# A change to a kernel

A Trainium2 kernel in raw Bass. Each change is traced through the code before it is run; then its result is given, and at the end why.

## The inputs

From the reference program:

~~~python
D_MODEL = 1024
BATCH = 1
SEQ = 256
DEPTH = 2
GRID_W = 64
CTX_LEN = 256
EPS = 1e-6
D_FF = 2816
LRU_WIDTH = 512
LRU_HEADS = 8
LRU_HEAD_DIM = LRU_WIDTH // LRU_HEADS
CONV_WIDTH = 4
CONV_LEFT = 2
RG_C = 8.0
MLP_GROUPS = 4
MLP_GROUP_DIM = 128
MLP_WIDTH = MLP_GROUPS * MLP_GROUP_DIM
CHUNK = 128
ROWS_PER_CHUNK = CHUNK // GRID_W
MIX_WIDTH = LRU_WIDTH + MLP_WIDTH
IN_PROJ_WIDTH = 2 * LRU_WIDTH + 2 * MLP_WIDTH
N_MOD = 9
kernel_name = "hybrid_rglru_chunkmlp_macaron_dit"
_drawn_inputs = setup_inputs
def setup_inputs(seed: int = 0) -> dict:
    key = jax.random.key(seed)
    ks = jax.random.split(key, 32)
    f32 = jnp.float32
    def nrm(k, shape, s):
        return jax.random.normal(k, shape, f32) * s
    def gain(k, shape):
        return 1.0 + 0.02 * jax.random.normal(k, shape, f32)
    u = jax.random.uniform(ks[20], (DEPTH, 2, LRU_WIDTH), f32, minval=0.9, maxval=0.999)
    a0 = u ** (1.0 / RG_C)
    lru_lambda = jnp.log(a0) - jnp.log1p(-a0)
    return {
        "x": nrm(ks[0], (BATCH, SEQ, D_MODEL), 1.0),
        "c": nrm(ks[1], (BATCH, D_MODEL), 1.0),
        "ctx": nrm(ks[2], (BATCH, CTX_LEN, D_MODEL), 1.0),
        "c_ctx": nrm(ks[3], (D_MODEL,), 1.0),
        "w_ada": nrm(ks[4], (DEPTH, D_MODEL, N_MOD * D_MODEL), 0.5 * D_MODEL ** -0.5),
        "b_ada": nrm(ks[5], (DEPTH, N_MOD * D_MODEL), 0.02),
        "ffn1_norm_g": gain(ks[6], (DEPTH, D_MODEL)),
        "ffn1_w_in": nrm(ks[7], (DEPTH, D_MODEL, 2 * D_FF), D_MODEL ** -0.5),
        "ffn1_w_out": nrm(ks[8], (DEPTH, D_FF, D_MODEL), D_FF ** -0.5),
        "mix_norm_g": gain(ks[9], (DEPTH, D_MODEL)),
        "w_in_mix": nrm(ks[10], (DEPTH, D_MODEL, IN_PROJ_WIDTH), D_MODEL ** -0.5),
        "lru_conv_w": nrm(ks[11], (DEPTH, CONV_WIDTH, LRU_WIDTH), CONV_WIDTH ** -0.5),
        "lru_conv_b": nrm(ks[12], (DEPTH, LRU_WIDTH), 0.02),
        "lru_w_r": nrm(ks[13], (DEPTH, 2, LRU_HEADS, LRU_HEAD_DIM, LRU_HEAD_DIM), LRU_HEAD_DIM ** -0.5),
        "lru_b_r": nrm(ks[14], (DEPTH, 2, LRU_WIDTH), 0.02),
        "lru_w_i": nrm(ks[15], (DEPTH, 2, LRU_HEADS, LRU_HEAD_DIM, LRU_HEAD_DIM), LRU_HEAD_DIM ** -0.5),
        "lru_b_i": nrm(ks[16], (DEPTH, 2, LRU_WIDTH), 0.02),
        "lru_lambda": lru_lambda,
        "sgu_norm_g": gain(ks[17], (DEPTH, MLP_WIDTH)),
        "sgu_w": nrm(ks[18], (DEPTH, MLP_GROUPS, CHUNK, CHUNK), CHUNK ** -0.5),
        "sgu_b": nrm(ks[19], (DEPTH, MLP_GROUPS, CHUNK), 0.02),
        "w_out_mix": nrm(ks[21], (DEPTH, MIX_WIDTH, D_MODEL), MIX_WIDTH ** -0.5),
        "ffn2_norm_g": gain(ks[22], (DEPTH, D_MODEL)),
        "ffn2_w_in": nrm(ks[23], (DEPTH, D_MODEL, 2 * D_FF), D_MODEL ** -0.5),
        "ffn2_w_out": nrm(ks[24], (DEPTH, D_FF, D_MODEL), D_FF ** -0.5),
        "final_norm_g": gain(ks[25], (D_MODEL,)),
    }
def setup_inputs(seed=0):
    import zlib
    import numpy as np
    out = dict(_drawn_inputs(seed))
    spreads = {}
    factors = {'ffn1_norm_g': 8.0,
     'mix_norm_g': 3.915,
     'lru_b_r': 37.353,
     'lru_b_i': 32.555,
     'sgu_norm_g': 8.0,
     'sgu_b': 8.0,
     'ffn2_norm_g': 8.0,
     'final_norm_g': 7.949,
     'lru_conv_b': 3.174}
    for name, (base, spread) in spreads.items():
        noise = np.random.default_rng([zlib.crc32(name.encode()), seed]).standard_normal(out[name].shape)
        drawn = base * np.exp(spread * noise) if base else spread * noise
        out[name] = __import__('jax').numpy.asarray(drawn.astype(out[name].dtype))
    for name, factor in factors.items():
        out[name] = (out[name] * factor).astype(out[name].dtype)
    return out
~~~

## The kernel

This version passes the check below. Parts that the changes do not touch are left out, as marked.

~~~python
from contextlib import ExitStack
import numpy as np
import concourse.bass as bass
from concourse import mybir
F32 = mybir.dt.float32
F32R = mybir.dt.float32r
ACT = mybir.ActivationFunctionType
ALU = mybir.AluOpType
AX_X = mybir.AxisListType.X
P = 128
D = 1024
KD = D // P
SEQ = 256
T = 512
DFF = 2816
KF = DFF // P
DEPTH = 2
LT = 4
NMOD = 9
EPS = 1e-6
RING = 4
SLOT = 8 * P
UP_SLOTS = 2 * KF
DOWN_SLOTS = 24
IN_SLOTS = 16
# ... lines 26 to 38 stand in the diff
C_CONV = C_GAIN + (DEPTH * 3 + 1) * KD
C_BR = C_CONV + DEPTH * 5 * LT
C_BI = C_BR + DEPTH * 2 * LT
C_LAM = C_BI + DEPTH * 2 * LT
# ... lines 43 to 67 stand in the diff
    with ExitStack() as ctx:
        def sb(name, shape, dt=F32, scope=ctx):
            return scope.enter_context(nc.sbuf_tensor(name, shape, dt))
# ... lines 71 to 83 stand in the diff
        n_shift = sb("n_shift", [P, DEPTH * 3, KD, 2])
        gates = sb("gates", [P, DEPTH * 3, KD, 2])
        par = sb("par", [P, N_PAR])
        c_cols = sb("c_cols", [P, KD, 32])
        ident = sb("ident", [P, P])
        ones = sb("ones", [P, P])
        lam_t = sb("lam_t", [P, 6, DEPTH * 2 * LT])
        half_b = sb("half_b", [P, 2, DEPTH * 2 * LT])
        tok = sb("tok", [P, 4])
        tokr = sb("tokr", [P, 4])
# ... lines 94 to 104 stand in the diff
        l_a = sb("l_a", [P, 4, T])
        y_lru = sb("y_lru", [P, LT, T])
# ... lines 107 to 112 stand in the diff
        bank = [ctx.enter_context(nc.psum_tensor(f"bank{i}", [P, 512], F32)) for i in range(8)]
        pa, po, p_ada, p_misc = bank[0:4], bank[4:6], bank[6], bank[7]
# ... lines 115 to 122 stand in the diff
        silu_ready, hid_ready = sem("silu_ready"), sem("hid_ready")
        hid_hi_ready, hid_lo_ready = sem("hid_hi_ready"), sem("hid_lo_ready")
        res_ready, sq_ready, sqsum_ready = sem("res_ready"), sem("sq_ready"), sem("sqsum_ready")
        ss_done, var_ready, rstd_ready = sem("ss_done"), sem("var_ready"), sem("rstd_ready")
        diag_ready, bcast_done = sem("diag_ready"), sem("bcast_done")
        zt_ready, z_hi_ready, z_ready = sem("zt_ready"), sem("z_hi_ready"), sem("z_ready")
        copy_ready, xc_ready, gate_mm = sem("copy_ready"), sem("xc_ready"), sem("gate_mm")
        ti_ready, exp_ready, bx_ready = sem("ti_ready"), sem("exp_ready"), sem("bx_ready")
        a_ready, sqrt_ready, scan_ready, m_ready = sem("a_ready"), sem("sqrt_ready"), sem("scan_ready"), sem("m_ready")
        gelu_ready, vvar_ready, vrstd_ready = sem("gelu_ready"), sem("vvar_ready"), sem("vrstd_ready")
        vn_ready, spatial_mm, zz_ready = sem("vn_ready"), sem("spatial_mm"), sem("zz_ready")
        y_ready, y_hi_ready = sem("y_ready"), sem("y_hi_ready")
        y_lo_dve, y_lo_pool = sem("y_lo_dve"), sem("y_lo_pool")
        lam_ready, bd_zero = sem("lam_ready"), sem("bd_zero")
        block = ctx.enter_context(nc.Block())
        HID0 = 2
        HID_LO0 = 1
# ... lines 140 to 144 left out
        def _(sp):
            def slot_dma(s, r):
                if isinstance(s, int) and s >= SLOTS:
                    return
                if not isinstance(s, int) or s >= RING:
# ... lines 150 to 169 stand in the diff
                    with sp.Fori(0, n - peel) as i:
# ... lines 171 to 206 stand in the diff
            sp.wait_ge(out_done, 16 * KD)
        @block.tensor
        def _(pe):
            def product(bank_ap, blk, r, rhs_hi, rhs_lo, start, stop):
                c = slice(blk * P, (blk + 1) * P)
# ... lines 212 to 245 stand in the diff
                    pe.wait_ge(const_ready, 1)
                pe.wait_ge(sqsum_ready, 6 * (n + 1))
                pe.wait_ge(res_ready, HID0 + KD * n)
                for src in (2, 1):
                    if src == 1:
                        pe.wait_ge(sq_ready, KD * (n + 1))
                    for m in range(w // P):
# ... lines 253 to 284 stand in the diff
                with pe.Fori(0, 2) as i:
                    for dd in range(4):
                        for part, n_blk in enumerate((8, 8, 6)):
                            q = 3 * dd + part
                            pe.wait_ge(lo_ready, at["slot"] + 1 + i * 12 + q)
                            if part == 0:
                                pe.wait_ge(res_ready, HID0 - 1 + at["tile"] + i * 4 + dd)
                            for b in range(n_blk):
                                k = 8 * part + b
                                if dd == 0 and k in (0, KF - 2, KF - 1):
                                    pe.wait_ge(hid_lo_ready, HID_LO0 + at["ffn"] * KF + max(k + 1, KF - 2))
# ... lines 296 to 303 stand in the diff
                wl = SEQ if l == DEPTH - 1 else T
                for q in range(IN_SLOTS):
                    pe.wait_ge(lo_ready, at["slot"] + q + 1)
# ... lines 307 to 326 left out
                    else:
                        dst = pa[t] if kind == 3 else po[t % 2]
                        for k in range(KD):
# ... lines 330 to 344 stand in the diff
                            m = pe.matmul(dst[:], bd[:, kind_ * 8 + d_ * 4 + t_, :], xc[:, t_, :], start=True, stop=True)
                        m.then_inc(gate_mm, 1)
                    if q >= 12:
# ... lines 348 to 352 left out
                        dst = (p_ada, p_misc)[g % 2]
# ... lines 354 to 357 left out
            def out_stage(l):
                at = AT[l, "out"]
                w = SEQ if l == DEPTH - 1 else T
                with pe.Fori(0, 2) as i:
                    for q in range(4):
                        pe.wait_ge(lo_ready, at["slot"] + 1 + i * 4 + q)
                        pe.wait_ge(res_ready, HID0 - 1 + at["tile"] + i * 4 + q)
                        if q < 2:
                            pe.wait_ge(copy_ready, 8 * (l + 1))
                        for k in range(KD):
                            if q == 0:
# ... lines 369 to 381 stand in the diff
                norm(3 * l + 1)
                in_stage(l)
                out_stage(l)
# ... lines 385 to 389 left out
        def _(act):
# ... lines 391 to 408 left out
            def norm(n):
                if n == 3 * DEPTH:
                    return
                w = dft(n)
                for k in range(KD):
                    act.wait_ge(zt_ready, KD * n + k + 1)
                    act.activation(z_hi[:, k, 0:w], scr[:, k % 3, 0:w], ACT.Copy).then_inc(z_hi_ready, 1)
# ... lines 416 to 513 left out
        def _(dve):
            chain = [0]
            def link(ins):
                chain[0] += 1
                ins.then_inc(dve_chain, 1)
                dve.wait_ge(dve_chain, chain[0])
            def split_lo(s, r):
                if isinstance(s, int) and s >= SLOTS:
# ... lines 522 to 537 stand in the diff
                for s in range(streams(w)):
                    c = slice(s * SEQ, (s + 1) * SEQ)
                    m = dve.scalar_tensor_tensor(res[:, d, c], po[d % 2][:, c], gates[:, 3 * l + norm_i, d, s:s + 1],
                                                 res[:, d, c], ALU.mult, ALU.add)
                m.then_inc(res_ready, 1)
            def norm(n):
                w = dft(n)
                m4 = w // P
                dve.wait_ge(ss_done, n + 1)
                dve.tensor_scalar(tok[:, 0:m4], po[0][:, 0:m4], 1.0 / D, EPS, ALU.mult, ALU.add).then_inc(var_ready, 1)
                dve.wait_ge(rstd_ready, n + 1)
                dve.tensor_tensor(scr[:, 0, 0:w].rearrange("p (m j) -> p m j", j=P),
# ... lines 550 to 555 stand in the diff
                    if n == 3 * DEPTH:
                        link(dve.tensor_tensor(scr[:, k % 3, 0:w], res[:, k, 0:w], po[1][:, 0:w], ALU.mult))
                        g = C_GAIN + n * KD + k
                        dve.tensor_scalar(res[:, k, 0:w], scr[:, k % 3, 0:w], par[:, g:g + 1], None, ALU.mult).then_inc(zt_ready, 1)
                        continue
                    if k >= 3:
                        dve.wait_ge(z_ready, KD * n + k - 2)
                    link(dve.tensor_tensor(scr[:, k % 3, 0:w], res[:, k, 0:w], po[1][:, 0:w], ALU.mult))
                    for s in range(streams(w)):
                        c = slice(s * SEQ, (s + 1) * SEQ)
# ... lines 566 to 600 stand in the diff
                for q in range(DOWN_SLOTS):
                    dve.wait_ge(slot_done, at["slot"] + q + 1)
# ... lines 603 to 612 stand in the diff
                c = C_CONV + l * 5 * LT + t
                link(dve.tensor_scalar(o, xpad[:, t % 2, :, 0:SEQ], par[:, c:c + 1], par[:, c + 4 * LT:c + 4 * LT + 1],
# ... lines 615 to 628 left out
            def scans(l, t):
# ... lines 630 to 643 left out
                dve.tensor_tensor(y_lru[:, t, :], l_bx[:, r0, :], l_bx[:, r0 + 1, :], ALU.add).then_inc(scan_ready, 1)
            def in_stage(l):
                at = AT[l, "in"]
                wl = SEQ if l == DEPTH - 1 else T
                m4 = wl // P
                for q in range(IN_SLOTS):
                    dve.wait_ge(slot_done, at["slot"] + q + 1)
                    s = at["slot"] + q + 4
                    dve.wait_ge(raw_in[q % 4], 16 * (s // RING + 1))
                    dve.tensor_copy(w_hi[:, q % 4, :], raw[:, q % 4, :]).then_inc(hi_ready, 1)
# ... lines 654 to 659 stand in the diff
                        for m_ in range(m4):
                            m = dve.bn_stats(bn6[:, m_, :], pa[m_][:])
# ... lines 662 to 704 left out
            def softplus():
# ... lines 706 to 722 left out
                dve.tensor_scalar(half_b[:, 1, :], par[:, C_BI:C_BI + DEPTH * 2 * LT], 0.5, None, ALU.mult).then_inc(lam_ready, 1)
            dve.memset(mhalf[:], -0.5).then_inc(hid_ready, HID0)
            dve.memset(bn2[:], 0.0).then_inc(res_ready, HID0)
# ... lines 726 to 737 stand in the diff
                norm(3 * l + 1)
                in_stage(l)
# ... lines 740 to 745 left out
        def _(pool):
            chain = [0]
            def link(ins):
                chain[0] += 1
                ins.then_inc(pool_chain, 1)
                pool.wait_ge(pool_chain, chain[0])
            def bias_of(l, m):
                c = C_BADA + (l * NMOD + m) * KD
# ... lines 754 to 761 stand in the diff
                g = C_GAIN + n * KD
                pool.tensor_tensor(n_gain[:, n, :, :], n_gain[:, n, :, :],
# ... lines 764 to 771 stand in the diff
            def norm(n):
                w = dft(n)
                m4 = w // P
                for d in range(1, 7):
                    pool.wait_ge(sq_ready, KD * n + d + 1)
# ... lines 777 to 788 stand in the diff
                                       ALU.subtract).then_inc(z_ready, 1)
            def in_stage(l):
                wl = SEQ if l == DEPTH - 1 else T
                for u in range(8):
# ... lines 793 to 796 left out
                    pool.tensor_tensor(l_bx[:, r, :], l_bx[:, r, :], xc[:, u // 2, :], ALU.mult).then_inc(bx_ready, 1)
# ... lines 798 to 800 left out
                    if u == 3:
                        pool.wait_ge(vvar_ready, l + 1)
                        m4 = wl // P
                        link(pool.tensor_scalar(tok[:, 0:m4], bn2[:, 0:m4, 1], EPS, None, ALU.add))
                        pool.tensor_tensor(tokr[:, 0:m4], tok[:, 0:m4], mhalf[:, 0:m4], ALU.pow).then_inc(vrstd_ready, 1)
                for k in range(1, KD, 2):
                    pool.wait_ge(y_hi_ready, 8 * l + k + 1)
                    src = y_lru if k < 4 else y_sgu
                    pool.tensor_tensor(z_lo[:, k, 0:wl], src[:, k % 4, 0:wl], z_hi[:, k, 0:wl].bitcast(F32),
                                       ALU.subtract).then_inc(y_lo_pool, 1)
            def zero_blocks(l):
                pool.wait_ge(slot_done, AT[l, "in"]["slot"])
# ... lines 813 to 817 left out
            pool.affine_select(out=ident[:], in_=ident[:], compare_op=ALU.not_equal, fill=1.0, base=0,
                               pattern=[[-1, P]], channel_multiplier=1).then_inc(const_ready, 1)
# ... lines 820 to 844 stand in the diff
    def columns(w):
        n = w.shape[1] // P
        return w.reshape(KD, P, n, P).transpose(2, 1, 0, 3).reshape(n, P, SLOT)
    for f in range(2):
        up = w_in[f].reshape(KD, P, 2, KF, P).transpose(3, 2, 1, 0, 4).reshape(UP_SLOTS, P, SLOT)
        down = np.zeros((KD, P, 24, P), w_out[f].dtype)
        down[:, :, :KF] = w_out[f].reshape(KF, P, KD, P).transpose(2, 1, 0, 3)
        down = down.reshape(KD, P, 3, SLOT).transpose(0, 2, 1, 3).reshape(DOWN_SLOTS, P, SLOT)
# ... lines 853 to 862 left out
def kernel(**inputs):
# ... lines 864 to 866 left out
    x_t = np.concatenate([t["x"][0], t["ctx"][0]], axis=0).T.reshape(KD, P, T).transpose(1, 0, 2)
    cvec = np.stack([t["c"][0].reshape(KD, P), t["c_ctx"].reshape(KD, P)], axis=1)
    gains = np.stack([t["ffn1_norm_g"], t["mix_norm_g"], t["ffn2_norm_g"]], axis=1)
    conv = np.concatenate([t["lru_conv_w"], t["lru_conv_b"][:, None]], axis=1)
    params = np.concatenate([_columns(a) for a in (
# ... lines 872 to 885 stand in the diff
    nc = bacc.Bacc("TRN2", target_bir_lowering=False, num_devices=1)
    args = [nc.dram_tensor(k, v.shape, F32, kind="ExternalInput").ap() for k, v in arrays.items()]
# ... lines 888 to 891 left out
~~~

## The check

Each version is built for the chip and then run in the instruction-level simulator with its race detector on. The run must end, and the outputs must be finite and agree with the reference within bounds. A version can fail by a data race, a semaphore race, a deadlock, NaN or inf, wrong values, a read of memory that it has not written, or a refusal by the build. The simulator fills memory that was never written with NaN and refuses most reads of bytes that still belong to an earlier tile.

## Change 1, to the kernel above

~~~diff
--- before.py
+++ after.py
@@ -26,13 +26,13 @@
 OUT_SLOTS = 8
 LAYER_SLOTS = 2 * (UP_SLOTS + DOWN_SLOTS) + IN_SLOTS + OUT_SLOTS
 SLOTS = DEPTH * LAYER_SLOTS
-CHUNKS = DEPTH * NMOD * 2
-LAYER_CHUNKS = NMOD * 2
-UNITS = 4 * CHUNKS
+ADA_ORDER = [(0, 0), (0, 1), (0, 2), (0, 3), (0, 4), (0, 7), (0, 5), (0, 6), (0, 8), (1, 0), (1, 1),
+             (1, 2), (1, 3), (1, 4), (1, 7), (1, 5), (1, 6), (1, 8)]
+assert sorted(ADA_ORDER) == [(l, m) for l in range(DEPTH) for m in range(NMOD)]
+HEAD_MODS = 2
+RING_MODS = {(0, 0): 4, (0, 1): 1, (1, 0): 2, (1, 1): 0}
+GAP_MODS = {1: 2, 2: 2, 3: 2, 4: 2, 5: 1}
 ADA_RING = 2
-HEAD_CHUNKS = 4
-UP_ADA = {(0, 0): 11, (0, 1): 11, (1, 0): 4, (1, 1): 0}
-DOWN_ADA = {(0, 0): 6, (0, 1): 0, (1, 0): 0, (1, 1): 0}
 C_CVEC = 0
 C_BADA = C_CVEC + KD * 2
 C_GAIN = C_BADA + DEPTH * NMOD * KD
@@ -43,25 +43,31 @@
 C_SGU = C_LAM + DEPTH * 2 * LT
 N_PAR = C_SGU + DEPTH * LT
 def schedule():
-    at, slot, chunk, ffn, tile = {}, 0, HEAD_CHUNKS, 0, 0
+    at, slot, mod, ring, pre, ffn, tile = {}, 0, HEAD_MODS, 0, HEAD_MODS, 0, 0
     for l in range(DEPTH):
-        for part in ("ffn0", "mix", "ffn1"):
+        for i, part in enumerate(("ffn0", "mix", "ffn1")):
+            n = 3 * l + i
+            at["norm", n] = dict(mod=mod, pre=pre, mods=GAP_MODS.get(n, 0))
+            mod += GAP_MODS.get(n, 0)
+            pre += GAP_MODS.get(n, 0)
             if part == "mix":
-                at[l, "in"] = dict(slot=slot, chunk=chunk)
+                at[l, "in"] = dict(slot=slot)
                 slot += IN_SLOTS
                 at[l, "out"] = dict(slot=slot, tile=tile)
                 slot += OUT_SLOTS
             else:
                 f = int(part[3])
-                at[l, "up", f] = dict(slot=slot, chunk=chunk, ffn=ffn, ada=UP_ADA[l, f])
+                mods = RING_MODS[l, f]
+                at[l, "up", f] = dict(slot=slot, mod=mod, ring=ring, ffn=ffn, mods=mods)
                 slot += UP_SLOTS
-                chunk += UP_ADA[l, f]
-                at[l, "down", f] = dict(slot=slot, chunk=chunk, ffn=ffn, tile=tile, ada=DOWN_ADA[l, f])
+                mod += mods
+                ring += mods
+                at[l, "down", f] = dict(slot=slot, ffn=ffn, tile=tile)
                 slot += DOWN_SLOTS
-                chunk += DOWN_ADA[l, f]
                 ffn += 1
             tile += KD
-    assert slot == SLOTS and chunk == CHUNKS
+    at["norm", 3 * DEPTH] = dict(mods=0)
+    assert slot == SLOTS and mod == len(ADA_ORDER)
     return at
 AT = schedule()
 def build(nc, x_t, params, ada_w, weights, gate_w, sgu_w, sgu_b, out):
@@ -71,13 +77,15 @@
         def sem(name):
             return ctx.enter_context(nc.semaphore(name))
         res = sb("res", [P, KD, T])
+        with ExitStack() as ada_scope:
+            ada_z = sb("ada_z", [P, KD, SLOT], F32, ada_scope)
         z_hi = sb("z_hi", [P, KD, T], F32R)
         z_lo = sb("z_lo", [P, KD, T], F32R)
         raw = sb("raw", [P, RING, SLOT])
         w_hi = sb("w_hi", [P, RING, SLOT], F32R)
         w_lo = sb("w_lo", [P, RING, SLOT], F32R)
-        ada_raw = sb("ada_raw", [P, ADA_RING, 4, 256])
-        ada_rows = sb("ada_rows", [P, 512])
+        ada_raw = sb("ada_raw", [P, ADA_RING, SLOT])
+        ada_turned = sb("ada_turned", [P, KD, 32])
         scr = sb("scr", [P, 3, T])
         mods = sb("mods", [P, DEPTH * NMOD * KD, 2])
         n_gain = sb("n_gain", [P, DEPTH * 3, KD, 2])
@@ -94,11 +102,11 @@
         mhalf = sb("mhalf", [P, 4])
         bn6 = sb("bn6", [P, 4, 6])
         bn2 = sb("bn2", [P, 4, 2])
+        with ExitStack() as ada_scope:
+            ada_pre = sb("ada_pre", [P, 2 * KD, SLOT], F32, ada_scope)
         with ExitStack() as ffn_scope:
             h_hi = sb("h_hi", [P, KF, T], F32R, ffn_scope)
             h_lo = sb("h_lo", [P, KF, T], F32R, ffn_scope)
-        xpad = sb("xpad", [P, 2, 2, SEQ + 3])
-        xc = sb("xc", [P, LT, T])
         l_s = sb("l_s", [P, 4, T])
         l_q = sb("l_q", [P, 4, T])
         l_bx = sb("l_bx", [P, 4, T])
@@ -107,6 +115,8 @@
         gl = sb("gl", [P, LT, T])
         v_n = sb("v_n", [P, 4, 512])
         y_sgu = sb("y_sgu", [P, LT, T])
+        xpad = sb("xpad", [P, 2, 2, SEQ + 3])
+        xc = sb("xc", [P, LT, T])
         bd = sb("bd", [P, 16, P])
         ws = sb("ws", [P, LT, P])
         bs = sb("bs", [P, LT, P])
@@ -115,8 +125,8 @@
         raw_in = [sem(f"raw_in{i}") for i in range(RING)]
         ada_in = [sem(f"ada_in{i}") for i in range(ADA_RING)]
         hi_ready, lo_ready, slot_done = sem("hi_ready"), sem("lo_ready"), sem("slot_done")
-        ada_used, rows_ready = sem("ada_used"), sem("rows_ready")
-        rows_turned, mods_ready = sem("rows_turned"), sem("mods_ready")
+        pre_in = [[sem(f"pre_in{m}_{i}") for i in range(4)] for m in range(2)]
+        ada_used, pre_done, mods_ready = sem("ada_used"), sem("pre_done"), sem("mods_ready")
         par_in, x_in, out_done, mix_in = sem("par_in"), sem("x_in"), sem("out_done"), sem("mix_in")
         const_ready, cvec_ready = sem("const_ready"), sem("cvec_ready")
         prepped, pool_chain, dve_chain, act_chain = sem("prepped"), sem("pool_chain"), sem("dve_chain"), sem("act_chain")
@@ -150,20 +160,34 @@
                     sp.wait_ge(lo_ready, s - (RING - 1))
                 src = weights[s] if isinstance(s, int) else weights[bass.ds(s, 1)].rearrange("a p n -> p (a n)")
                 sp.dma_start(raw[:, r, :], src).then_inc(raw_in[r], 16)
-            def unit_dma(u, r):
-                if isinstance(u, int) and u >= UNITS:
-                    return
-                if not isinstance(u, int) or u >= ADA_RING:
-                    sp.wait_ge(ada_used, u - (ADA_RING - 1))
+            def unit_dma(at, i, p):
+                if isinstance(i, int) and i == at["mods"] - 1 and p >= KD - ADA_RING:
+                    nxt = [a for a in ring_stages if a["ring"] > at["ring"]]
+                    if not nxt:
+                        return
+                    mod, p_ = nxt[0]["mod"], p - (KD - ADA_RING)
+                else:
+                    mod, p_ = at["mod"] + i, p + ADA_RING
+                r = p % ADA_RING
+                sp.wait_ge(ada_used, (at["ring"] + i) * KD + p + 1)
+                u = mod * KD + p_
                 src = ada_w[u] if isinstance(u, int) else ada_w[bass.ds(u, 1)].rearrange("a p n -> p (a n)")
-                sp.dma_start(ada_raw[:, r, :, :].rearrange("p a n -> p (a n)"), src).then_inc(ada_in[r], 16)
-            def stage(base, unit=None):
+                sp.dma_start(ada_raw[:, r, :], src).then_inc(ada_in[r], 16)
+            def pre_dma(dst, mod, m, pairs=range(4)):
+                for i in pairs:
+                    u = mod * KD + 2 * i
+                    sp.dma_start(dst[:, 2 * i:2 * i + 2, :],
+                                 ada_w[u:u + 2].rearrange("a p n -> p a n")).then_inc(pre_in[m][i], 16)
+            def stage(base):
                 def body(i):
                     for q in range(4):
                         slot_dma(base + 8 + i * 4 + q, q)
-                        if unit is not None and q < 2:
-                            unit_dma(unit + 2 + i * 4 + 2 * q, 0)
-                            unit_dma(unit + 3 + i * 4 + 2 * q, 1)
+                return body
+            def ring_mod(at):
+                def body(i):
+                    for p in range(KD):
+                        slot_dma(at["slot"] + 8 + i * KD + p, p % RING)
+                        unit_dma(at, i, p)
                 return body
             def run(body, n, peel):
                 if n - peel > 0:
@@ -171,36 +195,55 @@
                         body(i)
                 for i in range(n - peel, n):
                     body(i)
+            ring_stages = [AT[l, "up", f] for l in range(DEPTH) for f in range(2) if AT[l, "up", f]["mods"]]
             sp.dma_start(par[:], params).then_inc(par_in, 16)
-            unit_dma(0, 0)
-            unit_dma(1, 1)
             sp.dma_start(res[:], x_t).then_inc(x_in, 16)
-            for u in range(2, 4 * HEAD_CHUNKS + 2):
-                unit_dma(u, u % 2)
-                if u % 4 == 3:
-                    slot_dma(u // 4, u // 4)
+            pre_dma(ada_pre[:, 0:KD], 0, 0)
+            slot_dma(0, 0)
+            pre_dma(ada_pre[:, KD:2 * KD], 1, 1)
+            for s in range(1, RING):
+                slot_dma(s, s)
+            for r in range(ADA_RING):
+                sp.dma_start(ada_raw[:, r, :], ada_w[HEAD_MODS * KD + r]).then_inc(ada_in[r], 16)
             for s in range(RING, 8):
                 slot_dma(s, s % RING)
             for l in range(DEPTH):
                 for f in range(2):
                     up, down = AT[l, "up", f], AT[l, "down", f]
-                    n_ada = up["ada"]
-                    if n_ada:
-                        last = up["chunk"] + n_ada == CHUNKS
-                        run(stage(up["slot"], 4 * up["chunk"]), n_ada, 1 if last else 0)
-                    if n_ada < UP_SLOTS // 4:
-                        run(stage(up["slot"] + 4 * n_ada), UP_SLOTS // 4 - n_ada, 0)
+                    if up["mods"]:
+                        run(ring_mod(up), up["mods"], 1)
+                    run(stage(up["slot"] + KD * up["mods"]), (UP_SLOTS - KD * up["mods"]) // 4, 0)
                     final = l == DEPTH - 1 and f == 1
-                    run(stage(down["slot"], 4 * down["chunk"] if down["ada"] else None),
-                        DOWN_SLOTS // 4, 2 if final else 0)
+                    if final:
+                        run(stage(down["slot"]), DOWN_SLOTS // 4, 2)
+                        continue
+                    gap = AT["norm", 3 * l + 2 * f + 1]
+                    body = stage(down["slot"])
+                    for i in range(4):
+                        body(i)
+                        if i == 0:
+                            sp.wait_ge(slot_done, down["slot"])
+                        pre_dma(ada_z, gap["mod"], 1, (i,))
+                    with sp.Fori(4, DOWN_SLOTS // 4) as i:
+                        body(i)
+                    sp.wait_ge(slot_done, down["slot"] + DOWN_SLOTS)
+                    pre_dma(ada_pre[:, 0:KD], gap["mod"] + 1, 0)
                     if f == 0:
-                        sp.wait_ge(slot_done, AT[l, "in"]["slot"])
                         sp.wait_ge(bd_zero, l + 1)
                         for a in range(2):
                             sp.dma_start(bd[64 * a:64 * a + 64, :, 64 * a:64 * a + 64], gate_w[l, a]).then_inc(mix_in, 16)
                         sp.dma_start(ws[:], sgu_w[l]).then_inc(mix_in, 16)
                         sp.dma_start(bs[:], sgu_b[l].partition_broadcast(P)).then_inc(mix_in, 16)
-                        run(stage(AT[l, "in"]["slot"]), (IN_SLOTS + OUT_SLOTS) // 4, 0)
+                        body = stage(AT[l, "in"]["slot"])
+                        gap = AT["norm", 3 * l + 2]
+                        n_groups = (IN_SLOTS + OUT_SLOTS) // 4
+                        run(body, n_groups - 1, 0)
+                        sp.wait_ge(y_lo_dve, 4 * (l + 1))
+                        sp.wait_ge(y_lo_pool, 4 * (l + 1))
+                        pre_dma(ada_pre[:, KD:2 * KD], gap["mod"], 1)
+                        body(n_groups - 1)
+                        if gap["mods"] == 2:
+                            pre_dma(ada_pre[:, 0:KD], gap["mod"] + 1, 0)
             for k in range(KD):
                 sp.wait_ge(zt_ready, 6 * KD + k + 1)
                 sp.dma_start(out[k], res[:, k, 0:SEQ]).then_inc(out_done, 16)
@@ -212,34 +255,33 @@
                 pe.matmul(bank_ap, w_hi[:, r, c], rhs_hi, start=start, stop=False)
                 pe.matmul(bank_ap, w_hi[:, r, c], rhs_lo, start=False, stop=False)
                 return pe.matmul(bank_ap, w_lo[:, r, c], rhs_hi, start=False, stop=stop)
-            def ada_main(c, q):
-                if q == 0:
-                    if not isinstance(c, int) or c > 0:
-                        pe.wait_ge(rows_ready, c)
-                    if isinstance(c, int) and c == 0:
-                        pe.wait_ge(cvec_ready, 1)
-                pe.wait_ge(ada_in[q % 2], (c * 2 + q // 2 + 1) * 16)
-                half, kh = q // 2, q % 2
+            def ada_unit(dst, data, k):
+                w = data.rearrange("p (b j i) -> p b j i", b=KD, j=4)
                 for j in range(4):
-                    m = pe.matmul(p_ada[32 * j:32 * j + 32, half * 256:half * 256 + 256],
-                                  c_cols[:, kh * 4 + j, :], ada_raw[:, q % 2, j, :],
-                                  start=(kh == 0), stop=(kh == 1), tile_position=(0, 32 * j))
-                m.then_inc(ada_used, 1)
-            def ada_turn(c):
-                pe.wait_ge(rows_ready, c + 1)
-                if not isinstance(c, int) or c > 0:
-                    pe.wait_ge(mods_ready, c)
-                if isinstance(c, int) and c == 0:
-                    pe.wait_ge(const_ready, 1)
-                for q in range(4):
-                    m = pe.transpose(p_misc[:, q * P:(q + 1) * P], ada_rows[:, q * P:(q + 1) * P], ident[:])
-                m.then_inc(rows_turned, 1)
-            def ada_part(c, q):
-                if q < 2:
-                    ada_main(c, 2 * q)
-                    ada_main(c, 2 * q + 1)
-                if q == 2:
-                    ada_turn(c)
+                    m = pe.matmul(dst[32 * j:32 * j + 32, 0:256], c_cols[:, k, :], w[:, :, j, :],
+                                  start=(k == 0), stop=(k == KD - 1), tile_position=(0, 32 * j))
+                return m
+            def ring_unit(at, i, p):
+                if p == 0:
+                    pe.wait_ge(mods_ready, at["mod"] + i)
+                pe.wait_ge(ada_in[p % 2], (at["ring"] * 4 + i * 4 + p // 2 + 1) * 16)
+                ada_unit(p_ada, ada_raw[:, p % 2, :], p).then_inc(ada_used, 1)
+            def pre_unit(mod, m, k, data, count):
+                if k == 0 and mod >= HEAD_MODS:
+                    pe.wait_ge(mods_ready, mod - 1 + m)
+                if k % 2 == 0:
+                    pe.wait_ge(pre_in[m][k // 2], 16 * count)
+                mm = ada_unit((p_ada, p_misc)[m], data[:, k, :], k)
+                if k == KD - 1:
+                    mm.then_inc(pre_done, 1)
+            def gap_unit(n, m, k):
+                at = AT["norm", n]
+                if at["mods"] >= 2 - m:
+                    if m == 0:
+                        data = ada_pre[:, 0:KD]
+                    else:
+                        data = ada_pre[:, KD:2 * KD] if n % 3 == 2 else ada_z
+                    pre_unit(at["mod"] + 1 - m, m, k, data, n + 1)
             def norm(n):
                 w = dft(n)
                 if n == 0:
@@ -253,32 +295,46 @@
                         mm = pe.matmul(po[0][:, m:m + 1], scr[:, src, m * P:(m + 1) * P], ones[:, 0:1],
                                        start=(src == 2 and m == 0), stop=(src == 1), skip_group_check=True)
                 mm.then_inc(ss_done, 1)
+                for k in range(0, 4):
+                    gap_unit(n, 1, k)
                 pe.wait_ge(diag_ready, n + 1)
                 pe.matmul(po[1][:, 0:w], ones[:], scr[:, 0, 0:w], start=True, stop=True).then_inc(bcast_done, 1)
+                for k in range(4, KD):
+                    gap_unit(n, 1, k)
             def up_stage(l, f):
                 at = AT[l, "up", f]
                 n = 3 * l + 2 * f
                 w = dft(n)
-                def body(i, ada):
-                    for q in range(4):
-                        s = at["slot"] + i * 4 + q
-                        j2 = at["ffn"] * KF + i * 2 + q // 2
-                        pe.wait_ge(lo_ready, s + 1)
-                        if q % 2 == 0:
-                            pe.wait_ge(hid_ready, HID0 - 1 + j2)
-                        for k in range(KD):
-                            if q == 0:
-                                pe.wait_ge(z_ready, KD * n + k + 1)
-                            m = product(pa[q][:, 0:w], k, q, z_hi[:, k, 0:w], z_lo[:, k, 0:w], k == 0, k == KD - 1)
-                        m.then_inc(slot_done, 1)
-                        if ada:
-                            ada_part(at["chunk"] + i, q)
-                if at["ada"]:
-                    with pe.Fori(0, at["ada"]) as i:
-                        body(i, True)
-                if at["ada"] < UP_SLOTS // 4:
-                    with pe.Fori(at["ada"], UP_SLOTS // 4) as i:
-                        body(i, False)
+                def slot(i, p, first=False):
+                    q = p % 4
+                    j2 = at["ffn"] * KF + i * 2 + p // 2
+                    pe.wait_ge(lo_ready, at["slot"] + i * 4 + p + 1)
+                    if q % 2 == 0:
+                        pe.wait_ge(hid_ready, HID0 - 1 + j2)
+                    for k in range(KD):
+                        if first:
+                            pe.wait_ge(z_ready, KD * n + k + 1)
+                        m = product(pa[q][:, 0:w], k, q, z_hi[:, k, 0:w], z_lo[:, k, 0:w], k == 0, k == KD - 1)
+                        if k == KD - 1:
+                            m.then_inc(slot_done, 1)
+                        if first:
+                            gap_unit(n, 0, k)
+                for p in range(4):
+                    slot(0, p, p == 0)
+                    if at["mods"]:
+                        ring_unit(at, 0, p)
+                if at["mods"]:
+                    for p in range(4, KD):
+                        slot(0, p)
+                        ring_unit(at, 0, p)
+                if at["mods"] > 1:
+                    with pe.Fori(1, at["mods"]) as i:
+                        for p in range(KD):
+                            slot(i * 2, p)
+                            ring_unit(at, i, p)
+                with pe.Fori(max(1, 2 * at["mods"]), UP_SLOTS // 4) as i:
+                    for p in range(4):
+                        slot(i, p)
             def down_stage(l, f):
                 at = AT[l, "down", f]
                 w = dft(3 * l + 2 * f)
@@ -296,8 +352,6 @@
                                 m = product(po[dd % 2][:, 0:w], b, q % RING, h_hi[:, k, 0:w], h_lo[:, k, 0:w],
                                             k == 0, k == KF - 1)
                             m.then_inc(slot_done, 1)
-                            if at["ada"]:
-                                ada_part(at["chunk"] + i * 3 + q // 4, q % 4)
             def in_stage(l):
                 at = AT[l, "in"]
                 n = 3 * l + 1
@@ -330,15 +384,18 @@
                             if q == 0:
                                 pe.wait_ge(z_ready, KD * n + k + 1)
                             m = product(dst[:, 0:w], k, q % 4, z_hi[:, k, 0:w], z_lo[:, k, 0:w], k == 0, k == KD - 1)
+                            if q == 0 and k < KD - 1:
+                                gap_unit(n, 0, k)
                     m.then_inc(slot_done, 1)
+                    if q == 0:
+                        gap_unit(n, 0, KD - 1)
                     if 4 <= q < 12:
                         u = q - 4
                         t_, d_ = u // 2, u % 2
                         pe.wait_ge(xc_ready, 4 * l + t_ + 1)
                         if u == 0:
                             pe.wait_ge(mix_in, 64 * (l + 1))
-                            pe.wait_ge(mods_ready, at["chunk"])
-                            pe.wait_ge(rows_ready, at["chunk"])
+                            pe.wait_ge(mods_ready, AT["norm", n]["mod"] + 2)
                         if u or l:
                             pe.wait_ge(ti_ready, 8 * l + u)
                         for kind_, dst in ((0, p_ada), (1, p_misc)):
@@ -369,13 +426,12 @@
                                 pe.wait_ge(y_lo_dve if k % 2 == 0 else y_lo_pool, 4 * l + k // 2 + 1)
                             m = product(po[q % 2][:, 0:w], k, q, z_hi[:, k, 0:w], z_lo[:, k, 0:w], k == 0, k == KD - 1)
                         m.then_inc(slot_done, 1)
-            for c in range(HEAD_CHUNKS):
-                for q in range(4):
-                    ada_main(c, q)
-                if c:
-                    ada_turn(c - 1)
-            ada_turn(HEAD_CHUNKS - 1)
+            pe.wait_ge(cvec_ready, 1)
+            for k in range(KD):
+                pre_unit(0, 0, k, ada_pre[:, 0:KD], 1)
             norm(0)
+            for k in range(KD):
+                pre_unit(1, 1, k, ada_pre[:, KD:2 * KD], 1)
             for l in range(DEPTH):
                 up_stage(l, 0)
                 down_stage(l, 0)
@@ -522,16 +578,15 @@
                     return
                 dve.wait_ge(hi_ready, s + 1)
                 dve.tensor_tensor(w_lo[:, r, :], raw[:, r, :], w_hi[:, r, :].bitcast(F32), ALU.subtract).then_inc(lo_ready, 1)
-            def ada_copy(c):
-                dve.wait_ge(ada_used, c * 4 + 4)
-                if not isinstance(c, int) or c > 0:
-                    dve.wait_ge(rows_turned, c)
-                dve.tensor_copy(ada_rows[:], p_ada[:]).then_inc(rows_ready, 1)
-            def ada_sum(c):
-                dve.wait_ge(rows_turned, c + 1)
-                src = p_misc.rearrange("p (t j r) -> p t r j", t=4, j=4)[:, :, 0:2, :]
-                dst = mods[:, c * 4:c * 4 + 4, :] if isinstance(c, int) else mods[:, bass.ds(c * 4, 4), :]
-                dve.tensor_reduce(dst, src, AX_X, ALU.add).then_inc(mods_ready, 1)
+            def ada_turn(mod, m):
+                link(dve.transpose(ada_turned.rearrange("p b r -> p (b r)"), (p_ada, p_misc)[m][:, 0:256]))
+                dst = mods[:, mod * KD:mod * KD + KD, :] if isinstance(mod, int) else mods[:, bass.ds(mod * KD, KD), :]
+                dve.tensor_copy(dst, ada_turned[:, :, 0:2]).then_inc(mods_ready, 1)
+            def pre_turn(n, m):
+                at = AT["norm", n]
+                if at["mods"] >= 2 - m:
+                    dve.wait_ge(pre_done, at["pre"] + 2 - m)
+                    ada_turn(at["mod"] + 1 - m, m)
             def residual(l, norm_i, d, w, tile):
                 if d == 0:
                     dve.wait_ge(prepped, 6 * l + 2 * norm_i + 2)
@@ -550,6 +605,9 @@
                                   ident[:].unsqueeze(1).to_broadcast([P, m4, P]),
                                   tokr[:, 0:m4].unsqueeze(2).to_broadcast([P, m4, P]), ALU.mult).then_inc(diag_ready, 1)
                 dve.wait_ge(bcast_done, n + 1)
+                if n == 0:
+                    dve.wait_ge(pre_done, 2)
+                    ada_turn(1, 1)
                 if n < 3 * DEPTH:
                     dve.wait_ge(prepped, 2 * n + 1)
                 for k in range(KD):
@@ -566,35 +624,49 @@
                         m = dve.tensor_scalar(scr[:, k % 3, c], scr[:, k % 3, c], n_gain[:, n, k, s:s + 1],
                                               n_shift[:, n, k, s:s + 1], ALU.mult, ALU.add)
                     m.then_inc(zt_ready, 1)
+                    if n == 0 and k == 4:
+                        split_lo(1, 1)
+                pre_turn(n, 1)
             def up_stage(l, f):
                 at = AT[l, "up", f]
                 w = dft(3 * l + 2 * f)
-                def body(i, ada):
-                    for q in range(4):
-                        s = at["slot"] + i * 4 + q
-                        j = at["ffn"] * KF + i * 2 + q // 2
-                        dve.wait_ge(slot_done, s + 1)
-                        if q % 2 == 1:
-                            dve.wait_ge(silu_ready, j + 1)
-                            dve.wait_ge(hid_lo_ready, HID_LO0 + j)
-                            dve.tensor_tensor(scr[:, 2, 0:w], scr[:, q // 2, 0:w], pa[q][:, 0:w], ALU.mult).then_inc(hid_ready, 1)
-                        split_lo(s + 4, q)
-                        if q % 2 == 1:
-                            dve.wait_ge(hid_hi_ready, j + 1)
-                            jj = bass.ds(i * 2 + q // 2, 1)
-                            dve.tensor_tensor(h_lo[:, jj, 0:w].rearrange("p a n -> p (a n)"), scr[:, 2, 0:w],
-                                              h_hi[:, jj, 0:w].rearrange("p a n -> p (a n)").bitcast(F32),
-                                              ALU.subtract).then_inc(hid_lo_ready, 1)
-                        if ada and q == 1:
-                            ada_copy(at["chunk"] + i)
-                        if ada and q == 3:
-                            ada_sum(at["chunk"] + i)
-                if at["ada"]:
-                    with dve.Fori(0, at["ada"]) as i:
-                        body(i, True)
-                if at["ada"] < UP_SLOTS // 4:
-                    with dve.Fori(at["ada"], UP_SLOTS // 4) as i:
-                        body(i, False)
+                def slot(i, p):
+                    q = p % 4
+                    s = at["slot"] + i * 4 + p
+                    dve.wait_ge(slot_done, s + 1)
+                    if q % 2 == 1:
+                        jj = i * 2 + p // 2
+                        j = at["ffn"] * KF + jj
+                        dve.wait_ge(silu_ready, j + 1)
+                        dve.wait_ge(hid_lo_ready, HID_LO0 + j)
+                        dve.tensor_tensor(scr[:, 2, 0:w], scr[:, q // 2, 0:w], pa[q][:, 0:w], ALU.mult).then_inc(hid_ready, 1)
+                    split_lo(s + 4, q)
+                    if q % 2 == 1:
+                        dve.wait_ge(hid_hi_ready, j + 1)
+                        hid = slice(jj, jj + 1) if isinstance(jj, int) else bass.ds(jj, 1)
+                        dve.tensor_tensor(h_lo[:, hid, 0:w].rearrange("p a n -> p (a n)"), scr[:, 2, 0:w],
+                                          h_hi[:, hid, 0:w].rearrange("p a n -> p (a n)").bitcast(F32),
+                                          ALU.subtract).then_inc(hid_lo_ready, 1)
+                def ring_mod(i):
+                    for p in range(KD):
+                        slot(i * 2, p)
+                        if isinstance(i, int) and p == 0:
+                            pre_turn(3 * l + 2 * f, 0)
+                    dve.wait_ge(ada_used, (at["ring"] + i + 1) * KD)
+                    ada_turn(at["mod"] + i, 0)
+                if at["mods"]:
+                    ring_mod(0)
+                else:
+                    for p in range(4):
+                        slot(0, p)
+                        if p == 0:
+                            pre_turn(3 * l + 2 * f, 0)
+                if at["mods"] > 1:
+                    with dve.Fori(1, at["mods"]) as i:
+                        ring_mod(i)
+                with dve.Fori(max(1, 2 * at["mods"]), UP_SLOTS // 4) as i:
+                    for p in range(4):
+                        slot(i, p)
             def down_stage(l, f):
                 at = AT[l, "down", f]
                 w = dft(3 * l + 2 * f)
@@ -603,10 +675,6 @@
                     if q % 3 == 2:
                         residual(l, 2 * f, q // 3, w, at["tile"])
                     split_lo(at["slot"] + q + 4, q % 4)
-                    if at["ada"] and q % 4 == 1:
-                        ada_copy(at["chunk"] + q // 4)
-                    if at["ada"] and q % 4 == 3:
-                        ada_sum(at["chunk"] + q // 4)
             def conv(l, t):
                 dve.wait_ge(copy_ready, 8 * l + t + 1)
                 o = xc[:, t, :].rearrange("p (s n) -> p s n", s=2)
@@ -654,6 +722,8 @@
                     if q < 4:
                         conv(l, q)
                     split_lo(s, q % 4)
+                    if q == 0:
+                        pre_turn(3 * l + 1, 0)
                     if 5 <= q < 13:
                         decay(l, q - 5)
                     if q == 7:
@@ -726,12 +796,12 @@
             dve.memset(bn6[:], 0.0).then_inc(hid_lo_ready, HID_LO0)
             dve.wait_ge(par_in, 16)
             softplus()
-            for c in range(HEAD_CHUNKS):
-                ada_copy(c)
-                ada_sum(c)
-            for s in range(RING):
+            dve.wait_ge(pre_done, 1)
+            ada_turn(0, 0)
+            split_lo(0, 0)
+            norm(0)
+            for s in range(2, RING):
                 split_lo(s, s)
-            norm(0)
             for l in range(DEPTH):
                 up_stage(l, 0)
                 down_stage(l, 0)
@@ -754,8 +824,9 @@
                 return par[:, c:c + KD].unsqueeze(2).to_broadcast([P, KD, 2])
             def prep_norm(l, i):
                 n = 3 * l + i
-                pool.wait_ge(mods_ready, l * LAYER_CHUNKS + 2 * (3 * i + 2))
-                a, b = (l * NMOD + 3 * i) * KD, (l * NMOD + 3 * i + 1) * KD
+                at = [ADA_ORDER.index((l, 3 * i + j)) for j in range(2)]
+                pool.wait_ge(mods_ready, max(at) + 1)
+                a, b = at[0] * KD, at[1] * KD
                 pool.tensor_tensor(n_shift[:, n, :, :], mods[:, a:a + KD, :], bias_of(l, 3 * i), ALU.add)
                 link(pool.tensor_tensor(n_gain[:, n, :, :], mods[:, b:b + KD, :], bias_of(l, 3 * i + 1), ALU.add))
                 link(pool.tensor_scalar(n_gain[:, n, :, :], n_gain[:, n, :, :], 1.0, None, ALU.add))
@@ -764,8 +835,9 @@
                                    par[:, g:g + KD].unsqueeze(2).to_broadcast([P, KD, 2]), ALU.mult).then_inc(prepped, 1)
             def prep_gate(l, i):
                 n = 3 * l + i
-                pool.wait_ge(mods_ready, l * LAYER_CHUNKS + 2 * (3 * i + 3))
-                a = (l * NMOD + 3 * i + 2) * KD
+                at = ADA_ORDER.index((l, 3 * i + 2))
+                pool.wait_ge(mods_ready, at + 1)
+                a = at * KD
                 link(pool.tensor_tensor(gates[:, n, :, :], mods[:, a:a + KD, :], bias_of(l, 3 * i + 2), ALU.add))
                 pool.tensor_scalar(gates[:, n, :, :], gates[:, n, :, :], 1.0 if i == 1 else 0.5, None,
                                    ALU.mult).then_inc(prepped, 1)
@@ -777,12 +849,14 @@
                     if d > 1:
                         pool.wait_ge(sqsum_ready, 6 * n + d - 1)
                     pool.tensor_tensor(scr[:, 2, 0:w], scr[:, 2, 0:w], scr[:, d % 2, 0:w], ALU.add).then_inc(sqsum_ready, 1)
+                pool.wait_ge(var_ready, n + 1)
+                pool.tensor_tensor(tokr[:, 0:m4], tok[:, 0:m4], mhalf[:, 0:m4], ALU.pow).then_inc(rstd_ready, 1)
                 if n == 0:
                     prep_norm(0, 0)
-                pool.wait_ge(var_ready, n + 1)
-                pool.tensor_tensor(tokr[:, 0:m4], tok[:, 0:m4], mhalf[:, 0:m4], ALU.pow).then_inc(rstd_ready, 1)
                 if n == 3 * DEPTH:
                     return
+                if n and n % 3 != 2:
+                    pool.wait_ge(pre_done, AT["norm", n]["pre"] + 1)
                 for k in range(KD):
                     pool.wait_ge(z_hi_ready, KD * n + k + 1)
                     pool.tensor_tensor(z_lo[:, k, 0:w], scr[:, k % 3, 0:w], z_hi[:, k, 0:w].bitcast(F32),
@@ -820,25 +894,17 @@
             pool.wait_ge(par_in, 16)
             norm(0)
             for l in range(DEPTH):
-                if l:
-                    prep_norm(l, 2)
-                    prep_gate(l, 2)
-                else:
-                    prep_gate(0, 0)
-                    prep_norm(0, 1)
+                prep_gate(l, 0)
+                prep_norm(l, 1)
                 norm(3 * l + 1)
                 zero_blocks(l)
-                if l == 0:
-                    prep_gate(0, 1)
-                    prep_norm(0, 2)
+                prep_gate(l, 1)
+                prep_norm(l, 2)
                 in_stage(l)
                 norm(3 * l + 2)
+                prep_gate(l, 2)
                 if l == 0:
-                    prep_gate(0, 2)
                     prep_norm(1, 0)
-                    prep_gate(1, 0)
-                    prep_norm(1, 1)
-                    prep_gate(1, 1)
                 norm(3 * l + 3)
 def _weight_stream(w_in, w_out, w_in_mix, w_out_mix):
     parts = []
@@ -872,14 +938,14 @@
         cvec, t["b_ada"], gains, t["final_norm_g"], conv, t["lru_b_r"], t["lru_b_i"], t["lru_lambda"],
         t["sgu_norm_g"])], axis=1)
     assert params.shape == (P, N_PAR)
-    ada_w = t["w_ada"].reshape(DEPTH, 2, 4, P, LAYER_CHUNKS, 2, 256).transpose(0, 4, 5, 1, 3, 2, 6)
+    ada_w = np.stack([t["w_ada"][l, :, m * D:(m + 1) * D] for l, m in ADA_ORDER])
     weights = np.concatenate([part for l in range(DEPTH) for part in _weight_stream(
         (t["ffn1_w_in"][l], t["ffn2_w_in"][l]), (t["ffn1_w_out"][l], t["ffn2_w_out"][l]),
         t["w_in_mix"][l], t["w_out_mix"][l])], axis=0)
     gate_w = np.stack([t["lru_w_r"], t["lru_w_i"]], axis=1).reshape(DEPTH, 2, 2, LT, 2, 64, 64)
     gate_w = gate_w.transpose(0, 4, 5, 1, 2, 3, 6).reshape(DEPTH, 2, 64, 16, 64)
     arrays = {
-        "x_t": x_t, "params": params, "ada_w": ada_w.reshape(UNITS, P, SLOT), "weights": weights,
+        "x_t": x_t, "params": params, "ada_w": ada_w.reshape(len(ADA_ORDER) * KD, P, D), "weights": weights,
         "gate_w": gate_w, "sgu_w": t["sgu_w"].transpose(0, 3, 1, 2), "sgu_b": t["sgu_b"],
     }
     arrays = {k: np.ascontiguousarray(v) for k, v in arrays.items()}
~~~

### Trace

1. The hunks, in order.
 - Constants: `ADA_ORDER`, `RING_MODS`, `GAP_MODS` replace the chunk counts.
 - `schedule()`: new fields `mod`, `ring`, `pre`.
 - SBUF: `ada_z` (32 KiB) is freed just before `z_hi`/`z_lo`, `ada_pre` (64 KiB) just before `h_hi`/`h_lo`; `ada_raw` is reshaped, `ada_turned` replaces `ada_rows`; `xpad`, `xc` move after `y_sgu`.
 - Semaphores: `pre_in[2][4]`, `pre_done` in; `rows_ready`, `rows_turned` out.
 - SP: `unit_dma`, `pre_dma`, `ring_mod`, new load order.
 - PE: `ada_unit`, `ring_unit`, `pre_unit`, `gap_unit` on `p_ada`/`p_misc`.
 - DVE: `ada_turn`, `pre_turn`, new `up_stage`, head splits moved.
 - Pool: indices through `ADA_ORDER`, `pow` before `prep_norm`, a `pre_done` wait, new preparation order.
 - Host: `ada_w` becomes [144, 128, 1024].

2. Schedule. Head mods 0, 1. up(0,0) has mods 2..5, ring 0. Norm 1: 6, 7, pre 2. Norm 2: 8, 9, pre 4. up(0,1): 10, ring 4. Norm 3: 11, 12, pre 6. up(1,0): 13, 14, ring 5. Norm 4: 15, 16, pre 8. Norm 5: 17, pre 10. The end is 18, so the assert holds.

3. Do consumers look up the right mod in time? `prep_norm(0,1)` needs positions 3, 4, `mods_ready` 5, met by the ring of up(0,0). `prep_gate(0,1)` needs 7, from the end of DVE norm 1. `prep_norm(0,2)` uses positions 7 and 5, so 8, from `pre_turn(1, 0)` at q=0. `prep_gate(0,2)` needs 9, `prep_norm(1,0)` 11 (ring of up(0,1)), `prep_gate(1,0)` 12, `prep_norm(1,1)` 14, `prep_gate(1,1)` 16, `prep_norm(1,2)` 17, the last gate 18. Each comes before the Pool's next needed work. `prepped` counts 1..12 in the order of the waits `2 * n + 1` and `6 * l + 2 * norm_i + 2`.

4. Arithmetic of one mod. Unit k holds rows k*128+p, matching `c_cols[:, k, :]`. `w[:, :, j, :]` selects columns b*128+32j+i, 256 of them. Output quadrant j has rows r and columns 32b+i. The Trainium skill says VectorE transposes independent 32×32 blocks, so partition 32j+i, column 32b+r results, and `ada_turned[:, :, 0:2]` is channel b*128+32j+i. The result is right. `start=(k == 0)` clears only that quadrant of the bank, by the Trainium skill's PSUM page, so the four j groups do not erase each other. VectorE may read fp32 PSUM and write SBUF; only one input comes from PSUM.

5. Ring DMA. Initial loads are units 16, 17. For i=0, p=0, SP waits `ada_used` 1 and loads unit 2*8+2 into buffer 0. At p=6, `p_`=8 reaches the next mod's unit 0. In the last trip of up(0,0), i=3, p=6, `nxt[0]` is up(0,1), so unit 80. PE at up(0,1), p=0, waits (16+0+0+1)*16 on `ada_in[0]`: one initial load, fifteen more through i=3, p=4, and the prefetch at p=6 make 17. It agrees. The last trip of up(1,0) returns without a load at p = 6 and 7.

6. Can SP and PE block each other? At ring trip i, SP's slot load waits for `lo_ready` of local slot 8i+p+4, which DVE gives when slot 8i+p is done; `ring_unit` p follows that slot on PE. For i=1, p=0, PE waits `mods_ready` 3, given by DVE after slot 7 and `ada_used` 8. DVE's `split_lo` at slot 7 needs local slot 11, loaded by SP at i=0, p=3. No cycle. The tail `Fori(max(1, 2 * at["mods"]), 11)` covers 8..10, 2..10, 4..10 and 1..10.

7. `pre_in` counts. PE expects `16 * (n + 1)`. Loads for m=1: head, norms 1, 2, 3, 4, 5. For m=0: head, norms 1, 2, 3, 4; norm 5 has one mod, skipped by `if gap["mods"] == 2` and by `at["mods"] >= 2 - m`. `pre_done`: norm 1 gives 3 then 4, norm 5 gives 11; the waits `pre + 2 - m` agree.

8. `ada_z` over `z_hi`/`z_lo`. Units 0..3 are 16 KiB, exactly `z_hi`; 4..7 are `z_lo`. Does a load hit live z? `sp.wait_ge(slot_done, down["slot"])` follows every up slot, so PE has finished with z. Does norm overwrite unread units? ACT writes `z_hi` after `zt_ready`, which DVE gives after `bcast_done`; PE issued units 0..3 before that matmul, and the Trainium skill says matmuls complete in program order. `z_lo` is written by Pool after `pre_done >= pre + 1`, the eighth unit. Norms 2 and 5 use `ada_pre` instead. This closes.

9. `ada_pre` over `h_hi`/`h_lo`. `h_hi` is first written after slot 1's product, while `gap_unit(n, 0, k)` sits inside slot 0 and the m=1 units inside norm. Head units of mods 0 and 1 precede `up_stage`. The load at the end of down waits all 24 `slot_done`, so h is no longer read.

10. `ada_pre` over the mix tensors. `l_s`, `l_q`, `l_bx`, `l_a` fill 32 KiB; `y_lru`, `gl`, `v_n`, `y_sgu` the next 32 KiB; `xpad` and later ones start at 64 KiB. Norm 1's m=0 half is read at q=0, before any gate product, whose results feed the `l_` tensors. Is the second half still live when norm 2's load is issued? SP waits `y_lo_dve` and `y_lo_pool` at 4(l+1), the last reads of `y_lru` and `y_sgu`; scans precede `y_lru`, the sgu work precedes `y_sgu`. The ACT lines writing these are left out, but those results feed the awaited values. SP's fifth group waits only for out-slot splits, which do not need the new loads.

11. Banks 6 and 7. `ring_unit` waits `mods_ready` at its own mod; `pre_unit` waits `mod - 1 + m`, both the count of all earlier mods. In `in_stage` the gates wait `mod + 2`. After the mix, PE has waited `y_lo`, which lies behind the gate and spatial readers. Mod 1 uses untouched `p_misc`. No two engines meet on a bank.

12. Head. DVE's `ident` read was formerly behind `rows_turned`; now `ss_done` is behind PE's `const_ready` wait. Pool's `pow` reads `mhalf` behind `var_ready`, a later DVE instruction than the memset. DVE waits `pre_done` 2 after `bcast_done`, PE issues mod 1 right after that broadcast, and `prep_norm` follows `rstd_ready` on Pool: no cycle. `split_lo(1, 1)` at k=4 waits for ACT's copy; ACT's head is left out, but it formerly had to deliver all four before norm 0, so it cannot depend on norm.

13. `ada_turned` reuse: `link` orders transpose before copy. The next transpose on the same queue comes after other DVE instructions with waits between; the Trainium skill calls the queue strict FIFO and says the next op waits for the pipe to empty. Space: `ada_turned` is 1 KiB against 2 KiB, and both staging buffers fit under what follows them.

14. No fault found. The riskiest access is ACT's `z_hi` write over `ada_z`, closed by units 0..3 standing ahead of the matmul that gives `bcast_done`. Remaining doubt lies in the builder's view of the [8, 32] moving operand and in the left-out ACT lines. The forecast is that the version passes.

Verdict before the run: it passes the check (chance of passing: 80 in 100).

### Result

The version failed with a data race.

~~~text
RaceCondition: Single-core race (core 0)
READ(ada_turned) without proper synchronization with prior op WRITE(ada_turned) which is DVE instruction #111, but this READ is only synchronized with DVE instructions through #108.
Prior Instruction I-7231 : DVE StreamTranspose wait:S[ada_used]>=R[DVE_tmp_7228] out=[dt.float32@ada_turned_set:[[256, 128], [1, 256]]] in=[dt.float32@bank6_set:[[512, 128], [1, 256]]]  update:S[dve_chain]++1
Current Instruction I-7233 : DVE TensorCopy out=[dt.float32@mods_set:R[DVE_tmp_7242][[288, 128], [1, 16]]] in=[dt.float32@ada_turned_set:[[256, 128], [32, 8], [1, 2]]]  update:S[mods_ready]++1
~~~

## Trying a fix

The message names a DVE `TensorCopy` reading `ada_turned` before the transpose, DVE instruction #111, is known to be complete; the copy is synchronized only through #108. The transpose waits on `ada_used` through a register, so it belongs to `ring_mod` inside `dve.Fori(1, at["mods"])`. There `link` adds one to the Python value `chain[0]` once, while the body runs for i = 1, 2, 3 in up(0,0). The wait constant fits i = 1; at i = 2 `dve_chain` already holds it, so the wait no longer covers the new transpose. After the loop `dve_chain` stands 2 above `chain[0]`, which weakens every later `link`. A repair needs a count that follows `mod`, outside `dve_chain`. The `ada_turned` reuse needs order too: `pre_turn(2, 1)` and `pre_turn(2, 0)`, like the pair of norm 3, have no printed DVE self-wait between them.

~~~diff
--- before.py
+++ after.py
@@ -128,4 +128,5 @@
         pre_in = [[sem(f"pre_in{m}_{i}") for i in range(4)] for m in range(2)]
         ada_used, pre_done, mods_ready = sem("ada_used"), sem("pre_done"), sem("mods_ready")
+        turn_ready = sem("turn_ready")
         par_in, x_in, out_done, mix_in = sem("par_in"), sem("x_in"), sem("out_done"), sem("mix_in")
         const_ready, cvec_ready = sem("const_ready"), sem("cvec_ready")
@@ -580,5 +581,8 @@
                 dve.tensor_tensor(w_lo[:, r, :], raw[:, r, :], w_hi[:, r, :].bitcast(F32), ALU.subtract).then_inc(lo_ready, 1)
             def ada_turn(mod, m):
-                link(dve.transpose(ada_turned.rearrange("p b r -> p (b r)"), (p_ada, p_misc)[m][:, 0:256]))
+                if not isinstance(mod, int) or mod > 0:
+                    dve.wait_ge(mods_ready, mod)
+                dve.transpose(ada_turned.rearrange("p b r -> p (b r)"), (p_ada, p_misc)[m][:, 0:256]).then_inc(turn_ready, 1)
+                dve.wait_ge(turn_ready, mod + 1)
                 dst = mods[:, mod * KD:mod * KD + KD, :] if isinstance(mod, int) else mods[:, bass.ds(mod * KD, KD), :]
                 dve.tensor_copy(dst, ada_turned[:, :, 0:2]).then_inc(mods_ready, 1)
~~~

Mods are turned in the order 0 to 17, so `turn_ready` reaches `mod + 1` exactly at each transpose, in and out of the loop, and `dve_chain` again matches `chain[0]`. The wait for `mods_ready` at `mod` counts earlier DVE copies only, so it cannot deadlock and orders the reuse of `ada_turned`. One more semaphore is taken. The main risk is a second fault further on, in the staging overlays or the left-out ACT lines, which the early stop hid. Chance of passing: 75 in 100.

The patched version failed with a data race.

~~~text
PsumBankConflict: PSUM bank conflict (core 0): DVE READ(bank6) and the earlier PE WRITE(bank6) both use PSUM bank 6, partitions 0-31, and nothing orders them: the earlier instruction is PE instruction #4477 and engine DVE is only synchronized with PE instructions through #4476. Two engines may not access one 2048-byte PSUM bank within the same 32-partition quadrant at the same time, reads included and whether or not their bytes overlap (here partitions 0-31 on PE and 0-127 on DVE): the bank is one single-ported RAM per partition and the hardware does not arbitrate. On trn2 the NEFF runs to completion and NRT reports TRAINIUM_NC_ERROR_TYPE_PSUM_COLLISION (NRT_EXEC_COMPLETED_WITH_ERR, code 1004), a colliding read can return corrupted data and a colliding Activation or DVE write is mostly dropped; measured for every pairing of a PE write, an Activation read or write and a DVE read or write in one block, clean across quadrants and across banks. Order the two with a semaphore wait, or put them on different banks. (neuron-cc's scheduler fences such pairs, in a pass concourse does not run; 
~~~

### A second try, on top of the first

The `ada_turned` race is gone; a second fault that it hid now shows. DVE reads bank 6 knowing PE through #4476, while #4477 writes only partitions 0-31, as the j = 0 matmul of `ada_unit` does. Counting matmuls, with likely numbers for the left-out mix lines, puts #4477 at `ring_unit` with i = 1, p = 0 in up(1,0), right after the product whose `slot_done` is #4476. The DVE loop there is `Fori(1, 2)`, one trip. If such a loop hands its body the plain int 1, which is inferred, `isinstance(i, int) and p == 0` holds again. `pre_turn(3, 0)` then runs twice: `pre_done` at 8 lets it through, mod 12 is read from a bank that PE refills, and `mods_ready` gains one. The three-trip loop of up(0,0) escapes this. The repair must bind the turn to i = 0.

~~~diff
--- before.py
+++ after.py
@@ -655,5 +655,5 @@
                     for p in range(KD):
                         slot(i * 2, p)
-                        if isinstance(i, int) and p == 0:
+                        if isinstance(i, int) and i == 0 and p == 0:
                             pre_turn(3 * l + 2 * f, 0)
                     dve.wait_ge(ada_used, (at["ring"] + i + 1) * KD)
~~~

With i = 0 required, `pre_turn(3, 0)` runs once, `mods_ready` and `turn_ready` reach 18 with one turn per mod, and the next bank 6 read waits for `ada_used`. The calls with i = 0 are unchanged, so norm 2 and norm 3 still get their turn. No wait or buffer is added. What remains is that layer 1 after this point, its overlays and norm 5, has not yet been run, and that the single-trip reading is inferred. Chance of passing: 82 in 100.

The patched version passed the check.

The pass bears out the second cause: the edited condition differs only where `i` is a nonzero int, so the one-trip loop must hand its body one. The matmul count that placed #4477 rested on left-out mix lines. The first try's "`turn_ready` reaches `mod + 1` exactly at each transpose" was false while mod 12 was turned twice. The patch cures both faults and keeps the change; its `mods_ready` wait was not tested alone, nor the version on a chip.

## Why change 1 failed

Two rules decide. First, a constant wait in a rolled loop, on a semaphore that the loop's own body keeps raising, orders only the trip it was counted for, and the Trainium skill's VectorE page says that the DRAIN does not make a same-engine read-after-write safe. The old `ada_copy` and `ada_sum` used counts in `c` and no `link`. A chip is exposed too; stale values for this pair are not run.

Second, `isinstance(i, int)` tells how an index is represented, not which trip it is. The change used it in `ring_mod` to mark the first trip, and a loop of one trip passes it as well. A repeated `pre_turn` finds its `pre_done` count already met, so it reads bank 6 while PE may be writing the next mod there, which is the conflict of the second message. Its copy also lets `mods_ready` run ahead, so the guards of the bank on PE open one mod early. Before the change each turn was called with its own chunk number, and no branch on the type of `i` chose extra work.

The trace in hindsight. Step 13 went wrong: "`link` orders transpose before copy." It took the helper by name and did not run its count over the trips of the DVE `Fori`, though step 6 had run the slot counts there. For the reuse of `ada_turned` it also leaned on strict FIFO and the emptying pipe, although the page calls that gap not a data-visibility fence.

Steps 7 and 11 matched each wait to one turn per mod and did not ask how often the `pre_turn` inside `ring_mod` is called, so step 11's "No two engines meet on a bank." is false. Step 6 lists the tail loops, but not the middle loop of up(1,0), which has one trip.

Step 11 also miscounts: `mod - 1 + m` equals all earlier mods only for m = 1. For m = 0 it is one short and omits the m = 1 mod. The PSUM banks survive, since the two halves use `p_misc` and `p_ada`. But it gives no order between the m = 1 copy out of `ada_turned` and the m = 0 transpose into it; the patched version adds a wait for `mods_ready` there. Whether that pair alone would fail is not run.

To carry over. When a change calls a helper that waits on a build-time counter from inside a hardware loop, run its wait value against the semaphore on the second trip and after the loop; where a branch tests the index's type, check the loop that has a single trip.
